# A change to a kernel

A Trainium2 kernel in raw Bass. Each change is traced through the code before it is run; then its result is given, and at the end why.

## The inputs

From the reference program:

~~~python
D_MODEL = 1024
BATCH = 1
SEQ = 256
DEPTH = 1
HEAD_DIM = 64
BRANCH_WIDTH = D_MODEL // 2
N_BRANCHES = 4
N_HEADS = BRANCH_WIDTH // HEAD_DIM
SSM_HEADS = N_HEADS
SSM_GROUPS = 2
SSM_STATE = 128
SSM_CONV = 4
SSM_CHUNK = 256
SSM_BC = SSM_GROUPS * SSM_STATE
SSM_CONV_DIM = BRANCH_WIDTH + 2 * SSM_BC
MOBA_BLOCK = 256
MOBA_TOPK = 3
MOBA_Q_CHUNK = 64
FOX_Q_BLOCK = 128
SWA_WINDOW = 128
SWA_KV_HEADS = 2
REL_BUCKETS = 32
REL_MAX_EXACT = REL_BUCKETS // 2
REL_MAX_DISTANCE = 1024
N_BIAS_HEADS = 2 * N_HEADS
D_FF = 256 * math.ceil(8 * D_MODEL / 3 / 256)
NORM_EPS = 1e-6
SPLIT_SIZES = (
    BRANCH_WIDTH,
    SSM_CONV_DIM,
    SSM_HEADS,
    3 * BRANCH_WIDTH,
    3 * BRANCH_WIDTH,
    N_HEADS,
    BRANCH_WIDTH,
    2 * SWA_KV_HEADS * HEAD_DIM,
    N_BRANCHES * D_MODEL,
)
D_IN_PROJ = sum(SPLIT_SIZES)
SPLIT_POINTS = [int(v) for v in np.cumsum(SPLIT_SIZES)[:-1]]
CHUNK = 64
Q_BLOCK = 128
N_MIX_HEADS = D_MODEL // HEAD_DIM
RWKV_DECAY_LORA = 64
def setup_inputs(seed=0):
    out = dict(first_inputs(seed))
    for name, value in second_inputs(seed + 1).items():
        if name != "x":
            out[name + "_2"] = value
    return out
def setup_inputs(seed=0):
    import zlib
    import numpy as np
    out = dict(_drawn_inputs(seed))
    spreads = {}
    factors = {'conv_b': 3.3,
     'sinks': 2.795,
     'rwkv_w2_2': 6.622,
     'rwkv_a0_2': 4.159,
     'rwkv_k_k_2': 118.866,
     'rwkv_k_a_2': 3.15,
     'rwkv_gn_g_2': 15.496,
     'rwkv_gn_b_2': 39.949,
     'mla_q_norm_g_2': 8.0,
     'mla_kv_norm_g_2': 8.0,
     'mla_q_qk_g_2': 8.0,
     'mla_k_qk_g_2': 8.0,
     'gdn_o_norm_g_2': 13.124,
     'ln_ffn_g_2': 3.564,
     'rwkv_r_k_2': 4.069}
    for name, (base, spread) in spreads.items():
        noise = np.random.default_rng([zlib.crc32(name.encode()), seed]).standard_normal(out[name].shape)
        drawn = base * np.exp(spread * noise) if base else spread * noise
        out[name] = jnp.asarray(drawn.astype(out[name].dtype))
    for name, factor in factors.items():
        out[name] = (out[name] * factor).astype(out[name].dtype)
    return out
~~~

## The kernel

This version passes the check below. Parts that the changes do not touch are left out, as marked.

~~~python
from contextlib import ExitStack
import concourse.bass as bass
from concourse import mybir
F32 = mybir.dt.float32
F32R = mybir.dt.float32r
I32 = mybir.dt.int32
ALU = mybir.AluOpType
ACT = mybir.ActivationFunctionType
AX_X = mybir.AxisListType.X
P = 128
S = 256
TT = S // P
D = 1024
KD = D // P
# ... lines 15 to 17 left out
EPS = 1e-6
# ... lines 19 to 23 left out
RH = 6
# ... lines 25 to 29 left out
CHUNKS += [("branch", i, 4 * D) for i in range(4)]
CHUNKS += [("out1", i, KD * 512) for i in range(2)]
CHUNKS += [("ffn1", i, KD * 512) for i in range(FF1_CHUNKS)]
CHUNKS += [("down1", i, min(4, FF1_KT - 4 * i) * D) for i in range((FF1_KT + 3) // 4)]
# ... lines 34 to 36 left out
CHUNKS += [("down2", i, 4 * D) for i in range(FF2_KT // 4)]
# ... lines 38 to 91 left out
def norm_fills(n):
    return [(("norm", n, b), 4 + b) for b in range(4)]
# ... lines 94 to 144 left out
def build(nc, x, weights, params, params2, consts, tables, rel_bias, norm_final, positions, table_dram, out):
    with ExitStack() as ctx:
# ... lines 147 to 149 left out
        def sem(name):
            if name not in sems:
                sems[name] = ctx.enter_context(nc.semaphore(name))
            return sems[name]
# ... lines 154 to 159 left out
        X = sb("X", [P, TT, D])
        HN = placed("HN", [P, TT, D])
        HT = placed("HT", [P, KD, S])
        STAT = sb("STAT", [P, 64])
# ... lines 164 to 169 left out
        NF = placed("NF", [P, D])
        SM8 = placed("SM8", [P, 1792])
        DECAY_PARTS = over("DECAY_PARTS", "SM8", 1280, [512])
# ... lines 173 to 181 left out
        OVER_HT, OVER_HN = over("OVER_HT", "HT", 0, [KD, S]), over("OVER_HN", "HN", 0, [KD, S])
        MIX_LOW = over("MIX_LOW", "ARENA", 17408, [KD, S])
        FIRST_HIGH, FIRST_LOW = over("FIRST_HIGH", "BIAS", 0, [KD, S]), over("FIRST_LOW", "BIAS", KD * S, [KD, S])
# ... lines 185 to 226 left out
        GT = area(0, TT, 4 * D)
# ... lines 228 to 246 left out
        SQA, SQB = area(0, 2, D), area(8192, 2, D)
# ... lines 248 to 304 left out
        def fill_out(ins, name):
            ins.then_inc(sem(f"fill_out{FILLS[FILL_AT[name]][1]}"), 1)
# ... lines 307 to 327 left out
        def piece_source(k):
            kind, i, j = PIECES[k]
            width = CHUNKS[CHUNK_AT[kind, i]][2]
            rows = {"branch": 4, "down1": width // D, "down2": width // D}.get(kind, KD)
# ... lines 332 to 410 left out
                    sp.dma_start(POS[:, :], positions).then_inc(sem("late_in"), 16)
                sp.dma_start(rings[k % NRING][:, 0:width], src).then_inc(sem(f"weights_in{k % NRING}"), 16)
            for b in range(3):
                wait_fill_out(sp, ("down2", b))
                tt, dc = divmod(b, 2)
                sp.dma_start(out[0, tt * P:(tt + 1) * P, dc * 512:(dc + 1) * 512],
                             X[:, tt, dc * 512:(dc + 1) * 512]).then_inc(sem("out_stored"), 16)
            for j in range(2):
                if j:
                    wait_fill_out(sp, ("down2", 3))
                else:
                    sp.wait_ge(sem("last_half"), 1)
                cols = slice(512 + j * S, 512 + (j + 1) * S)
                sp.dma_start(out[0, P:S, cols], X[:, 1, cols]).then_inc(sem("out_stored"), 16)
            sp.wait_ge(sem("out_stored"), 16 * 5)
        SUMSQ, MEANSQ, RMS, RSTD = [STAT[:, 2 * i:2 * i + 2] for i in range(4)]
        HALF_SUMS = STAT[:, 54:62].rearrange("p (q t c) -> p q t c", q=2, t=TT)
        TWO_SUMS, TWO_SCALES = [STAT[:, a:a + 4].rearrange("p (t q) -> p t q", t=TT) for a in (0, 4)]
        SPARE = STAT[:, 62:63]
        JUNK = {1: area(0, 4, 512), 4: area(8192, 4, 512)}
        JUNK2 = [area(9728, 512)] + [SM8[:, 512 * i:512 * (i + 1)] for i in range(2)]
        TOKEN_NORMS = {0: 0, 2: 1}
        HALF_RSTD = STAT[:, 44:46]
        NEGM, RSUM, RREC, ESINK = [STAT[:, 8 + 4 * i:12 + 4 * i].rearrange("p (u t) -> p u t", u=2) for i in range(4)]
        DTT = STAT[:, 24:40]
        NSINK = STAT[:, 40:48]
        LATENT = STAT[:, 40:44].rearrange("p (g t) -> p g t", g=2)
        EGC = STAT[:, 48:51]
        EALOG = STAT[:, 51:52]
        SMALL = [STAT[:, 52 + i:53 + i] for i in range(2)]
        QKSS = area(22500, 16)
        POSF = area(22516, 2)
        SPX, DECAY, ACUM, FCUM, SPT = [SM8[0:NH, a:b] for a, b in ((0, 512), (512, 768), (768, 1024), (1024, 1280), (1280, 1792))]
        BETA, GCUM, EGCUM, EKEND, GAX, GSPT, GLOG = [SM8[0:RH, a:b] for a, b in (
            (0, 256), (256, 512), (512, 768), (768, 896), (1024, 1280), (1280, 1536), (1536, 1792))]
        @block.tensor
        def _(pe):
# ... lines 448 to 454 stand in the diff
            def open_fill(name):
                f = state["fill"]
                assert FILLS[f][0] == name, (FILLS[f], name)
                b = FILLS[f][1]
                if FILL_USES[f]:
                    pe.wait_ge(sem(f"fill_out{b}"), FILL_USES[f])
                return BK[b]
            def open_halves(upper, lower):
                o = [open_fill(upper)]
                state["fill"] += 1
                o.append(open_fill(lower))
                state["fill"] -= 1
                return o
            def close_fill(ins):
                state["fill"] += 1
                ins.then_inc(sem("fills_written"), 1)
            def open_job(job):
                j = state["job"]
                assert JOBS[j] == job, (JOBS[j], job)
                if j >= 4:
                    pe.wait_ge(sem(f"job_out{j % 4}"), j // 4)
                return BK[j % 4]
            def close_job(ins):
                state["job"] += 1
                ins.then_inc(sem("jobs_written"), 1)
            def chunk(kind, i, k, n):
                slot, turn = weight_slots(kind, i)
                pe.wait_ge(sem(f"weights_in{slot}"), 16 * turn)
                return rings[slot][:, 0:k * n].rearrange("p (k n) -> p k n", k=k)
            def product_f(o, w, a, n=P, ks=range(KD)):
                for k in ks:
                    wait_operand(k)
                    ins = pe.matmul(o, w[:, k, a:a + n], HT[:, k, :], start=(k == 0), stop=(k == KD - 1))
                return ins
            def keep_running(n):
                j = state["job"]
                if j >= 4:
# ... lines 492 to 494 left out
            def norm_transposes(n, meanwhile):
                banks = []
                for b in range(4):
                    banks.append(open_fill(("norm", n, b)))
                    state["fill"] += 1
                for tt in range(TT):
                    keep_running(meanwhile[tt])
                    pe.wait_ge(sem(f"hn{tt}_ready"), TOKEN_NORMS[n] + 1)
                    for b in range(4):
                        if tt and b == 2:
                            pe.wait_ge(sem("hn1_second"), TOKEN_NORMS[n] + 1)
                        for j in range(2):
                            k = 2 * b + j
                            ins = pe.transpose(banks[b][:, j * S + tt * P:j * S + (tt + 1) * P],
                                               HN[:, tt, k * P:(k + 1) * P], ident)
                        if tt == TT - 1:
                            ins.then_inc(sem("fills_written"), 1)
                keep_running(meanwhile[TT])
                state["operand"] = ("norm", n)
# ... lines 514 to 525 left out
            def f_job_split(kind, i, j, high, low):
                w = split_piece(kind, i, j)
                o = open_job((kind, i, j))
                for t in range(2):
                    ins = product3(o[:, t * S:(t + 1) * S],
                                   [[part[:, k, t * P:(t + 1) * P] for k in range(KD)] for part in w],
                                   [[part[:, k, :] for k in range(KD)] for part in (high, low)])
                close_job(ins)
            def f_jobs_split(kind, i, high=OVER_HT, low=OVER_HN):
                for j in range(2):
                    f_job_split(kind, i, j, high, low)
# ... lines 537 to 542 left out
            def x_transposes(kind, norm, dc):
                for tt in range(TT):
                    wait_job_out(pe, (kind, dc, tt))
                for b in (2 * dc, 2 * dc + 1):
                    o = open_fill(("norm", norm, b))
# ... lines 548 to 557 left out
            def hidden_start(kind, norm, between):
                state["operand"] = ("norm", norm)
# ... lines 560 to 564 left out
                state["job"] += 1
                b = open_job((kind, 0, 1))
                state["job"] -= 1
# ... lines 568 to 573 left out
            def t_half(kind, i, j, high, low, ready=None, between=None):
                w = split_piece(kind, i, j)
                for tt in range(TT):
                    if j == 0:
                        o = open_job((kind, i, tt))
                        state["job"] += 1
                    else:
                        o = job_bank((kind, i, tt))
                    for n in range(4):
                        k = 4 * j + n
                        if ready:
                            ready(k)
                        ins = product3(o[:, :], [[part[:, k, tt * P:(tt + 1) * P]] for part in (high, low)],
                                       [[part[:, n, :]] for part in w], first=(k == 0), last=(k == KD - 1), at=k)
                    if j:
                        ins.then_inc(sem("jobs_written"), 1)
                    if between and tt == 0:
                        between()
                if j == 0:
                    ins.then_inc(sem("first_halves"), 1)
            def t_jobs_split(kind, i, high, low):
                for j in range(2):
                    t_half(kind, i, j, high, low)
            zeros = FIRST_LOW[:, 0, 0:P].bitcast(F32)
            pe.wait_ge(sem("zeros_ready"), 1)
            for _ in range(20):
                pe.matmul(BK[0][:, 0:P], zeros, zeros, start=True, stop=True)
            pe.wait_ge(sem("params_in"), 16 * 2)
            norm_transposes(0, (0, 0, 0))
            pe.wait_ge(sem("tables_in"), 16 * 2)
            o = open_fill(("table",))
            close_fill(pe.matmul(o[0:2 * NH, 0:384], RELB[:, :], tbl("onehot")[0:32, :], start=True, stop=True))
            keep_running(2)
            first = (FIRST_HIGH, FIRST_LOW)
            stream = [[part[:, k, :] for k in range(KD)] for part in first]
            w = piece_parts(0)
            o = open_job(("in1", 0, 0))
            def first_pass(a, b, ready):
                for k in range(KD):
                    ready(k)
                    pe.matmul(o[:, 0:S], w[b][:, k, 0:P], first[a][:, k, :], start=(k + a + b == 0),
                              stop=(b == 1 and k == KD - 1), skip_group_check=True)
                    for tt in range(TT):
                        ins = pe.matmul(o[:, S + tt * P:S + (tt + 1) * P], first[a][:, k, tt * P:(tt + 1) * P],
                                        w[b][:, k, P:2 * P], start=False, stop=(b == 1 and k == KD - 1),
                                        skip_group_check=True)
                return ins
# ... lines 621 to 628 stand in the diff
                if k % 4 == 0:
                    pe.wait_ge(sem("first_low_by_dve" if k else "first_low_by_pool"), 1)
            first_pass(0, 0, high_parts)
            first_pass(1, 0, low_operand)
            close_job(first_pass(0, 1, low_weights))
            w = split_piece("in1", 0, 1)
            o = open_job(("in1", 0, 1))
            close_job(product3(o[:, 0:S], [[part[:, k, :] for k in range(KD)] for part in w], stream))
            f_job_split("in1", 1, 0, *first)
            wait_fill_out(pe, ("table",))
            f_job_split("in1", 1, 1, *first)
            for i in (2, 3):
                f_jobs_split("in1", i, *first)
                if i == 2:
                    pe.wait_ge(sem("dt_ready"), 1)
                    o = open_fill(("dt_T",))
                    for tt in range(TT):
                        ins = pe.matmul(o[:, tt * NH:(tt + 1) * NH], SM8[0:NH, tt * P:(tt + 1) * P],
                                        ident[0:NH, 0:NH], start=True, stop=True)
                    close_fill(ins)
            f_jobs_split("in1", 4, *first)
            pe.wait_ge(sem("conv_done"), 8)
            for tt in range(TT):
                o = open_fill(("xs_T", tt))
                for k in range(4):
                    ins = pe.transpose(o[:, k * P:(k + 1) * P], XBC[:, k, tt * P:(tt + 1) * P], ident)
                close_fill(ins)
            for g in range(2):
                o = open_fill(("cb", g))
                pe.matmul(o[:, 0:S], XBC[:, 4 + g, 0:P], XBC[:, 6 + g, :], start=True, stop=True)
                close_fill(pe.matmul(o[:, S:384], XBC[:, 4 + g, P:S], XBC[:, 6 + g, P:S], start=True, stop=True))
            for i in range(5, 11):
                (t_jobs_split if ("in1", i) in TOKEN_CHUNKS else f_jobs_split)("in1", i, *first)
            def row_of(h, n, sign):
                a = ident if sign > 0 else negident[:, :]
                return a[0:NH, h:h + 1].to_broadcast([NH, n])
# ... lines 665 to 752 left out
            def gate_piece(p):
# ... lines 754 to 756 left out
                for tt in range(TT):
                    if j == 0:
                        o = open_job(("gate", i, tt))
                        state["job"] += (1 if tt == 0 else -1)
# ... lines 761 to 830 left out
            def down(kind, high, low, nk, ready, fills):
                o = [bank_of((fills, b)) for b in range(4)]
                for b in range(4):
                    f = FILL_AT[fills, b]
                    pe.wait_ge(sem(f"fill_out{FILLS[f][1]}"), FILL_USES[f])
                def part(c, k, b):
                    t, (tt, dc) = 2 * c + k, divmod(b, 2)
                    w = split_piece(kind, c // 2, c % 2)
                    return product3(o[b][:, :], [[part[:, t, tt * P:(tt + 1) * P]] for part in (high, low)],
                                    [[part[:, k, dc * 512:(dc + 1) * 512]] for part in w],
                                    first=(t == 0), last=(t == nk - 1))
                for c in range(nk // 2 - 2):
                    for k in range(2):
                        ready(2 * c + k)
                        for b in range(4):
                            ins = part(c, k, b)
                    ins.then_inc(sem(kind + "_pieces_read"), 1)
                ready(nk - 1)
                for b in range(4):
                    for c in (nk // 2 - 2, nk // 2 - 1):
                        for k in range(2):
                            ins = part(c, k, b)
                    close_fill(ins)
            def last_mix_transposes():
                pe.wait_ge(sem("mixed_by_dve"), 3)
                mix_transposes((2, 3))
            state["operand"] = ("mix_T",)
            t_half("out1", 0, 0, OVER_HT, MIX_LOW, between=last_mix_transposes)
            t_half("out1", 0, 1, OVER_HT, MIX_LOW)
            t_half("out1", 1, 0, OVER_HT, MIX_LOW)
            x_transposes("out1", 1, 0)
            t_half("out1", 1, 1, OVER_HT, MIX_LOW)
            b, w = hidden_start("ffn1", 1, ("out1", 1, 1))
            pe.wait_ge(sem("rms_ready"), 1)
            o = open_fill(("rms_row",))
            for tt in range(TT):
                ins = pe.matmul(o[:, tt * P:(tt + 1) * P], RSTD[:, tt:tt + 1].to_broadcast([P, P]), ident,
                                start=True, stop=True)
            close_fill(ins)
            close_job(hidden_tile(b, 1, w, 1, range(KD)))
# ... lines 871 to 877 stand in the diff
            for t in range(2):
                ins = product3(o[:, t * S:(t + 1) * S], [[part[:, k, t * P:(t + 1) * P] for k in range(KD)] for part in w],
                               [[part[:, k, :] for k in range(KD)] for part in stream2])
            close_job(ins)
            w = split_piece("in2", 0, 1)
            o = open_job(("in2", 0, 1))
            stream2_tiles = [[part[:, k, :] for k in range(KD)] for part in stream2]
            product3(o[:, 0:S], [[part[:, k, 0:P] for k in range(KD)] for part in w], stream2_tiles)
            close_job(product3(o[0:ROPE, S:2 * S], [[part[:, k, P:P + ROPE] for k in range(KD)] for part in w],
                               stream2_tiles))
            f_job_split("in2", 1, 0, *stream2)
            wait_job_out(pe, ("in2", 0, 0))
            wait_job_out(pe, ("in2", 0, 1))
            o = open_fill(("key_T",))
            for tt in range(TT):
                ins = pe.transpose(o[:, tt * ROPE:(tt + 1) * ROPE], KRT[:, tt * P:(tt + 1) * P], ident[0:ROPE, 0:ROPE])
            close_fill(ins)
            pe.wait_ge(sem("stream_by_act"), 1)
            o = open_fill(("mla_ss",))
            for n, tiles in enumerate(((0, 1), (2,))):
                for tt in range(TT):
                    for t in tiles:
                        ins = pe.matmul(o[:, 2 * n + tt:2 * n + tt + 1], SQM[:, t, tt * P:(tt + 1) * P], ones[:, 0:1],
                                        start=(t == tiles[0]), stop=(t == tiles[-1]))
            close_fill(ins)
            for tt in range(TT):
                o = open_fill(("mla_q", tt))
                for t in range(2):
                    ins = pe.matmul(o[:, 0:MH * QK], CQF[:, t, tt * P:(tt + 1) * P],
                                    prm2("uq", t * 384, 384), start=(t == 0), stop=(t == 1))
                close_fill(ins)
            for tt in range(TT):
                o = open_fill(("mla_kv", tt))
                close_fill(pe.matmul(o[:, :], CQF[:, 2, tt * P:(tt + 1) * P], prm2("ukv", 0, 512),
                                     start=True, stop=True))
            f_job_split("in2", 1, 1, *stream2)
# ... lines 914 to 1080 left out
            def outputs(names, parts, state_q, state):
                for o, t, last in tile_slots(names):
# ... lines 1083 to 1089 left out
                    for pb in (0, HD):
                        ins = pe.matmul(o[pb:pb + HD, P:2 * P], state[pb:pb + HD, t, :], state_q(t)[pb:pb + HD, :],
# ... lines 1092 to 1208 left out
            def inverse(fam, part, after=None):
# ... lines 1210 to 1249 left out
                assert FILLS[state["fill"]][0] == gate
# ... lines 1251 to 1268 left out
            def out2(dc, tt, ks):
                o = job_bank(("out2", dc, tt))
                for k in ks:
                    if k == 0:
                        assert open_job(("out2", dc, tt)) is o
                        state["job"] += 1
# ... lines 1275 to 1342 left out
        def _(act):
# ... lines 1344 to 1354 left out
            def half_squares(m, tt, dc):
                n = 2 * (2 * tt + dc)
                if m == 2:
                    if n >= 3:
                        act.wait_ge(sem("half_sums"), 4 + n - 2)
# ... lines 1360 to 1365 left out
                act.activation(junk, X[:, tt, cols], ACT.Square, accum_out=HALF_SUMS[:, 0, tt, dc:dc + 1])\
                    .then_inc(sem("half_sums"), 1)
                if m == 2:
                    if n >= 2:
                        act.wait_ge(sem("half_sums"), 4 + n - 1)
                    act.wait_ge(sem("x_gained"), 2 * tt + dc + 1)
                    act.activation(JUNK2[(n + 1) % 3], HN[:, tt, cols], ACT.Square, accum_out=HALF_SUMS[:, 1, tt, dc:dc + 1])\
                        .then_inc(sem("half_sums"), 1)
            def token_root(m, tt):
                n = 2 * TOKEN_NORMS[m] + tt
                act.wait_ge(sem("token_sums"), n + 1)
                if m == 2:
                    act.activation(TWO_SCALES[:, tt, :], TWO_SUMS[:, tt, :], ACT.Sqrt, scale=1.0 / D)\
                        .then_inc(sem("token_roots"), 1)
                else:
                    act.activation(RMS[:, tt:tt + 1], SUMSQ[:, tt:tt + 1], ACT.Sqrt, bias=SMALL[0], scale=1.0 / D)\
                        .then_inc(sem("token_roots"), 1)
            def scale_second(m):
                act.wait_ge(sem("token_scales"), 2 * TOKEN_NORMS[m] + 2)
                src, scale = (HN, TWO_SCALES[:, 1, 1:2]) if m == 2 else (X, RSTD[:, 1:2])
                act.activation(HN[:, 1, 512:D], src[:, 1, 512:D], ACT.Copy, scale=scale).then_inc(sem("hn1_second"), 1)
            def split_high(k):
                if k >= len(PIECES):
                    return
                kind, i, _ = PIECES[k]
                slot, turn = weight_slots(kind, i)
                if PIECES[k] == ("in1", 1, 0):
                    act.wait_ge(sem("second_weights_in"), 16)
                else:
                    act.wait_ge(sem(f"weights_in{slot}"), 16 * turn)
                if PIECES[k] == ("in2", 0, 0):
                    act.wait_ge(sem("hidden_split"), FF1_CHUNKS)
                elif PIECES[k] == ("in2", 0, 1):
                    fill_arrived(act, ("down1", 3))
                elif PIECES[k][0:2] in (("down1", 5), ("down2", 7)):
                    wait_piece_used(act, k - (3 if PIECES[k] in OWN_PARTS else 2))
                elif kind == "ffn2" and PIECES[k] in FIRST_HIDDEN:
                    wait_piece_used(act, PIECE_AT["out2", 1, 0])
                elif PIECES[k] in (("ffn1", 1, 0), ("ffn2", 1, 0)):
                    act.wait_ge(sem("first_hidden_read"), 1 if kind == "ffn1" else 2)
                elif PIECES[k] == ("in1", 2, 0):
                    wait_piece_used(act, PIECE_AT["in1", 0, 0])
                elif k >= 2 and kind != "out2" and PIECES[k] != ("in1", 1, 0):
                    wait_piece_used(act, k - 2)
                act.activation(like_source(piece_parts(k)[0], k), piece_source(k), ACT.Copy).then_inc(sem("pieces_high"), 1)
            def norm_gains(n, banks=range(4)):
                gain = [prm("norm_mix", 0, 8), prm("norm_ffn", 0, 8), prm("ln_mix", 0, 8), prm("ln_ffn", 0, 8)][n]
                high = (FIRST_HIGH, OVER_HT, IN2_HIGH, OVER_HT)[n]
                for b in banks:
# ... lines 1415 to 1422 stand in the diff
                if n >= 2:
                    act.wait_ge(sem(stage_readers[n - 2][0]), stage_readers[n - 2][1])
                stage_readers.append(reader)
                n = S if job == ("in2", 6, 0) else 2 * S
                act.activation(staged(job)[:, 0:n], o[:, 0:n], ACT.Copy)
                return o
            stage_readers = []
            def gate_high(p):
                if p >= len(GATE_PIECES):
                    return
                slot, turn = weight_slots("gate", GATE_PIECES[p][0])
                act.wait_ge(sem(f"weights_in{slot}"), 16 * turn)
                if p >= 2:
                    wait_gate_piece_used(act, p - 2)
                high, _, src = gate_parts(p)
                act.activation(high, src, ACT.Copy).then_inc(sem("gate_high"), 1)
            def conv_tap(n, release=True):
                job, half, _ = conv_tile(n)
                w, bias = conv_weights(n)
                if n in CONV_SPLITS:
                    split_high(CONV_SPLITS[n])
                o = stage(job, ("conv_sum", min(n + 2, 17))) if half == 0 else job_bank(job)
                if n >= 2:
                    act.wait_ge(sem("conv_done"), n - 1)
                src = o[:, half * S:(half + 1) * S]
                if n < 8:
                    ins = act.activation(ACC[:, n % 2, :], src, ACT.Identity, bias=bias, scale=w[3])
                else:
                    ins = act.activation(ACC[:, n % 2, :], src, ACT.Copy, scale=w[3])
                ins.then_inc(sem("conv_tap"), 1)
                if (half or job == ("in2", 6, 0)) and release:
                    act.wait_ge(sem("conv_tap"), n + 1)
                    act.sem_inc(sem(f"job_out{JOB_AT[job] % 4}"), 1)
            def conv_tanh(n):
                act.wait_ge(sem("conv_sum"), n + 1)
                act.activation(TH[:, n % 2, :], ACC[:, n % 2, :], ACT.Tanh).then_inc(sem("conv_tanh"), 1)
            def convs(first, last):
# ... lines 1460 to 1464 left out
            def take(job, dst, scale=1.0):
                o = job_arrived(act, job)
                job_out(act.activation(dst, o[:, :], ACT.Copy, scale=scale), job)
            def take_fill(name, dst, n, scale=1.0, rows=P):
                o = fill_arrived(act, name)
                fill_out(act.activation(dst, o[0:rows, 0:n], ACT.Copy, scale=scale), name)
# ... lines 1471 to 1479 left out
            for tt in range(TT):
                act.wait_ge(sem(f"x{tt}_in"), 16)
                act.activation(HN[:, tt, :], X[:, tt, :], ACT.Square, accum_out=SUMSQ[:, tt:tt + 1])\
                    .then_inc(sem("token_sums"), 1)
# ... lines 1484 to 1533 left out
            def take_probs_T(u):
# ... lines 1535 to 1539 left out
                act.activation(PT_[:, u % 2, :], probsT_bank(u)[:, 0:384], ACT.Copy).then_inc(sem("probsT_by_act"), 1)
# ... lines 1541 to 1567 left out
            def y_high(i):
                if i == 0:
                    wait_gate_piece_used(act, 30)
                    for b in range(2):
                        o = fill_arrived(act, ("y_T", 0, b))
                        for j in range(2):
                            ins = act.activation(YT_HIGH[0][:, 2 * b + j, :], o[:, j * S:(j + 1) * S], ACT.Copy,
# ... lines 1575 to 1582 left out
                act.activation(flat(YT_HIGH[i % 2]), flat(YB[i]), ACT.Copy).then_inc(sem("y_high"), 1)
# ... lines 1584 to 1591 left out
            def mix_high(banks):
                for b in banks:
                    o = fill_arrived(act, ("mix_T", b))
                    act.activation(flat(OVER_HT[:, 2 * b:2 * b + 2, :]), o[:, :], ACT.Copy)\
                        .then_inc(sem("operand_high"), 1)
# ... lines 1597 to 1617 left out
            act.activation(RMS, SUMSQ, ACT.Sqrt, bias=SMALL[0], scale=1.0 / D).then_inc(sem("rms_root"), 1)
            for c in range(FF1_CHUNKS):
# ... lines 1620 to 1627 left out
                act.activation(flat(HID1_HIGH[:, 2 * c:2 * c + 2, :]), HF1[:, c % 2, :], ACT.Copy)\
# ... lines 1629 to 1640 left out
            for k in range(KD):
                wait_fill_out(act, ("norm", 2, k // 2))
                o = bank_of(("norm", 2, k // 2))
                ins = act.activation(HT[:, k, :], o[:, k % 2 * S:(k % 2 + 1) * S], ACT.Copy, scale=prm("ln_mix", k))
# ... lines 1645 to 1648 left out
            for t in range(2):
                act.activation(CQF[:, t, :], o[:, t * S:(t + 1) * S], ACT.Copy, scale=prm2("q_norm", t))
# ... lines 1651 to 1654 left out
            act.activation(rows[HD:HD + 32, :], rows[0:32, :], ACT.Copy)
            act.activation(levels[HD:P, 0:5, 0:HD], levels[HD:P, 0:5, HD:P], ACT.Copy).then_inc(sem("selectors_by_act"), 1)
# ... lines 1657 to 1662 left out
            act.activation(CQF[:, 2, :], o[:, 0:S], ACT.Copy, scale=prm2("kv_norm"))
            act.activation(SQM[:, 2, :], o[:, 0:S], ACT.Square)
            job_out(act.activation(KRT, o[0:ROPE, S:2 * S], ACT.Copy), ("in2", 0, 1))
            warm_root()
            def shift_tiles(i, j, tiles):
# ... lines 1668 to 1673 left out
                act.activation(STG[:, k % 2, 0:n], o[:, 0:n], ACT.Copy)
                for n, rt in enumerate(tiles):
                    ins = act.activation(RZ[:, rt, :], o[:, n * S:(n + 1) * S], ACT.Copy, scale=one_minus_mu[:, rt:rt + 1])
# ... lines 1677 to 1682 left out
            for tt in range(TT):
                o = fill_arrived(act, ("mla_q", tt))
                fill_out(act.activation(flat(QM[:, tt * MH:(tt + 1) * MH, :]), o[:, 0:MH * QK], ACT.Copy,
# ... lines 1686 to 1706 left out
            for t in range(2):
                act.activation(RATES_HIGH[:, :, 32 * t:32 * t + RH], rates[:, :, 384 + RH * t:384 + RH * (t + 1)], ACT.Copy)\
# ... lines 1709 to 1768 left out
            for g in range(6):
# ... lines 1770 to 1772 left out
                act.activation(STRICT["rw"][:, 2 * g:2 * g + 2, :], o[:, :, 1, :], ACT.Copy).then_inc(sem("strict_by_act"), 1)
                fill_out(act.activation(MB[:, 2 * g:2 * g + 2, :], o[:, :, 0, :], ACT.Copy), ("by_b", g))
# ... lines 1775 to 1778 left out
            def inverse(fam, part, after=None):
# ... lines 1780 to 1786 left out
                for g in range(3):
                    o = fill_arrived(act, (fam, "p", LEVELS - 1, g))
                    fill_out(act.activation(flat(PMC[HD:P, 4 * g:4 * g + 4, :]), o[HD:P, 0:256], ACT.Copy),
                             (fam, "p", LEVELS - 1, g))
                act.wait_ge(sem("turned_by_dve"), 15 * turn + 15)
                act.activation(VD[fam][HD:P, :, :], UM[fam][HD:P, :, :], ACT.Copy).then_inc(sem("halves_by_act"), 1)
                part(LEVELS - 1)
                for g in range(3):
                    o = fill_arrived(act, (fam, "tt", LEVELS - 1, g))
                    fill_out(act.activation(flat(VD[fam][0:HD, 4 * g:4 * g + 4, :]), o[0:HD, 0:256], ACT.Copy, scale=-1.0),
                             (fam, "tt", LEVELS - 1, g))
                gate_tanh(turn + 1)
            def rwkv_between(lv):
# ... lines 1800 to 1802 left out
                elif lv == 5:
# ... lines 1804 to 1808 left out
                    for q in range(2):
                        half = slice(q * HD, (q + 1) * HD)
                        ins = act.activation(CORNERS[half], GAT[half, :, half], ACT.Copy)
                    ins.then_inc(sem("corners_by_act"), 1)
                elif lv == 6:
                    for n in range(6):
                        o = fill_arrived(act, ("gkk", n))
                        ins = act.activation(flat(STRICT["gd"][:, 2 * n:2 * n + 2, :]), o[:, 0:2 * P], ACT.Copy)
                        fill_out(ins, ("gkk", n))
            def delta_between(lv):
                if lv == 2:
                    take_fill(("sa", 1), SA[:, 1, :], 384)
                elif lv == 4:
                    act.activation(OVER_HN[:, 3:5, :], Y_MLA, ACT.Copy).then_inc(sem("y2_high"), 1)
            def delta_after(lv):
# ... lines 1824 to 1832 left out
                elif lv == 5:
                    act.wait_ge(sem("y2_ready"), 1)
                    act.activation(OVER_HN[:, 0:3, :], Y_RW, ACT.Copy).then_inc(sem("y2_high"), 1)
# ... lines 1836 to 1849 left out
            for c in range(2):
                wait_fill_out(act, ("o_r", c))
                act.activation(token_half(OVER_HN[:, 5:8, :], c), token_half(Y_GD, c), ACT.Copy).then_inc(sem("y2_high"), 1)
            for k in range(out2 + 3, out2 + 6):
                split_high(k)
            norm_gains(3, (0, 1))
            for tt in range(TT):
                half_squares(4, tt, 0)
            norm_gains(3, (2, 3))
            for tt in range(TT):
                half_squares(4, tt, 1)
            def hidden2_high(q):
                act.wait_ge(sem("hidden_ready"), FF1_CHUNKS + q + 1)
                act.activation(flat(HID2_HIGH[:, 2 * q:2 * q + 2, :]), HF2[:, q % 2, :], ACT.Copy)\
                    .then_inc(sem("hidden_high"), 1)
            for q in range(2 * FF2_CHUNKS):
                c, j = divmod(q, 2)
                split_high(PIECE_AT["ffn2", c, j] + 2)
                o = job_arrived(act, ("ffn2", c, j))
                if q >= 2:
                    act.wait_ge(sem("hidden_split"), FF1_CHUNKS + q - 1)
                job_out(act.activation(HF2[:, q % 2, :], o[:, :], ACT.Relu), ("ffn2", c, j))
                if q:
                    hidden2_high(q - 1)
            hidden2_high(q)
            for k in range(PIECE_AT["down2", 0, 0] + 2, len(PIECES)):
                split_high(k)
        @block.vector
        def _(dve):
            steps = [0]
            def link(ins):
                steps[0] += 1
                ins.then_inc(sem("dve_steps"), 1)
                dve.wait_ge(sem("dve_steps"), steps[0])
            def bc(ap, shape):
                return ap.to_broadcast(shape)
            def flat(t):
                return t.rearrange("p a b -> p (a b)")
# ... lines 1888 to 1899 stand in the diff
                    src, scale = HN, TWO_SCALES[:, tt, 1:2]
                else:
                    ins = dve.reciprocal(RSTD[:, tt:tt + 1], RMS[:, tt:tt + 1])
                    src, scale = X, RSTD[:, tt:tt + 1]
                ins.then_inc(sem("token_scales"), 1)
                dve.wait_ge(sem("token_scales"), n + 1)
                n = 512 if tt else D
                dve.tensor_scalar(HN[:, tt, 0:n], src[:, tt, 0:n], scale, None, ALU.mult).then_inc(sem(f"hn{tt}_ready"), 1)
            operand_parts = [0]
            def operand_high_arrived():
                operand_parts[0] += 1
                dve.wait_ge(sem("operand_high"), operand_parts[0])
            def split_low(k):
                if k >= len(PIECES):
                    return
                dve.wait_ge(sem("pieces_high"), k + 1)
                high, low = [like_source(part, k) for part in piece_parts(k)]
                dve.tensor_tensor(low, piece_source(k), high.bitcast(F32), ALU.subtract)\
                    .then_inc(sem("pieces_split"), 1)
            def norm_gains(n, banks=range(4)):
# ... lines 1920 to 1933 stand in the diff
            def minus_abs(src, t):
                dve.scalar_tensor_tensor(out=t, in0=src, scalar=-1.0, in1=src, op0=ALU.mult, op1=ALU.min)\
                    .then_inc(sem("sp_minus_abs"), 1)
            def softplus(k, src, t, dst):
                if k:
                    minus_abs(src, t)
                dve.wait_ge(sem("sp_exp"), k + 1)
                dve.tensor_scalar(t, t, 1.0, None, ALU.add).then_inc(sem("sp_exp1"), 1)
                dve.wait_ge(sem("sp_ln"), k + 1)
                link(dve.scalar_tensor_tensor(out=dst, in0=src, scalar=0.0, in1=t, op0=ALU.max, op1=ALU.add))
            def conv_taps(n):
                job, half, _ = conv_tile(n)
                w, _ = conv_weights(n)
                if n in CONV_SPLITS:
                    split_low(CONV_SPLITS[n])
                dve.wait_ge(sem("conv_tap"), n + 1)
                o = staged(job)[:, half * S:(half + 1) * S]
                for tap in (2, 1, 0):
                    d = 3 - tap
                    a = ACC[:, n % 2, d:S]
                    ins = dve.scalar_tensor_tensor(out=a, in0=o[:, 0:S - d], scalar=w[tap], in1=a,
                                                   op0=ALU.mult, op1=ALU.add)
                    if tap:
                        link(ins)
                ins.then_inc(sem("conv_sum"), 1)
            def conv_out(n):
                dve.wait_ge(sem("conv_tanh"), n + 1)
                dve.scalar_tensor_tensor(out=conv_tile(n)[2], in0=TH[:, n % 2, :], scalar=1.0, in1=ACC[:, n % 2, :],
                                         op0=ALU.add, op1=ALU.mult).then_inc(sem("conv_done"), 1)
            def convs(first, last):
                for n in range(first, last):
                    conv_taps(n)
                    if n > first:
                        conv_out(n - 1)
                conv_out(last - 1)
            dve.wait_ge(sem("params_in"), 16 * 2)
            dve.tensor_scalar(prm("conv_w", 0, 32), prm("conv_w", 0, 32), 0.5, None, ALU.mult)
# ... lines 1971 to 1977 left out
            (high, low), src = piece_parts(0), piece_source(0)
            for n in range(2):
                dve.wait_ge(sem(f"first_weights_in{n}"), 16)
                dve.tensor_copy(high[:, 4 * n:4 * n + 4, :], src[:, 4 * n:4 * n + 4, :]).then_inc(sem("first_high"), 1)
            norm_gains(0)
            dve.wait_ge(sem("first_high"), 2)
            dve.tensor_tensor(low[:, 4:8, :], src[:, 4:8, :], high[:, 4:8, :].bitcast(F32), ALU.subtract)\
# ... lines 1985 to 2039 left out
            def gate_low(p):
# ... lines 2041 to 2043 left out
                high, low, src = gate_parts(p)
                dve.tensor_tensor(low, src, high.bitcast(F32), ALU.subtract).then_inc(sem("gate_split"), 1)
# ... lines 2046 to 2101 left out
            def normalise_ssd(p):
# ... lines 2103 to 2106 left out
                elif p == 12:
                    dve.wait_ge(sem("ya_sums"), 2)
                    dve.tensor_scalar(MEANSQ, SUMSQ, 1.0 / BW, EPS, ALU.mult, ALU.add).then_inc(sem("ya_means"), 1)
# ... lines 2110 to 2149 left out
            def gated(i, j):
                dc, tt = divmod(j, 2)
                o = job_arrived(dve, ("branch", i, j))
                g = GT[:, tt, i * D + dc * 512:i * D + (dc + 1) * 512]
# ... lines 2154 to 2164 left out
            def mix_low(banks):
                for b in banks:
                    operand_high_arrived()
# ... lines 2168 to 2201 left out
            dve.wait_ge(sem("half_sums"), 4)
            dve.tensor_tensor(SUMSQ, HALF_SUMS[:, 0, :, 0], HALF_SUMS[:, 0, :, 1], ALU.add).then_inc(sem("rms_sums"), 1)
# ... lines 2204 to 2206 left out
            def hidden_low(high, low, tiles, src, n):
                dve.wait_ge(sem("hidden_high"), n + 1)
                dve.tensor_tensor(flat(low[:, tiles, :]), src, flat(high[:, tiles, :]).bitcast(F32), ALU.subtract)\
# ... lines 2210 to 2288 left out
            dve.tensor_scalar(LATENT[:, 0, :], o[:, 0:2], 1.0 / 256, EPS, ALU.mult, ALU.add)
            fill_out(dve.tensor_scalar(LATENT[:, 1, :], o[:, 2:4], 1.0 / 128, EPS, ALU.mult, ALU.add), ("mla_ss",))
# ... lines 2291 to 2311 left out
            dve.tensor_scalar(QKSS, QKSS, 1.0 / QK, EPS, ALU.mult, ALU.add).then_inc(sem("qk_means"), 1)
# ... lines 2313 to 2319 left out
            for n, (m, gain) in enumerate(((QM, "q_qk"), (KM, "k_qk"))):
                link(dve.tensor_tensor(m[:, :, :], m[:, :, :], bc(QKSS[:, 8 * n:8 * n + 8].unsqueeze(2), [P, 8, QK]),
                                       ALU.mult))
                link(dve.tensor_tensor(m[:, :, :], m[:, :, :], bc(prm2(gain, 0, QK).unsqueeze(1), [P, 8, QK]),
# ... lines 2324 to 2371 left out
            def delta_rule_rows(u):
# ... lines 2373 to 2389 left out
                elif u == NU + 3:
                    dve.wait_ge(sem("gdn_cumulated"), 1)
                    high = DECAY_PARTS[0:RH, 0:S]
                    link(dve.tensor_copy(high, GCUM))
                    dve.tensor_tensor(DECAY_PARTS[32:32 + RH, 0:S], GCUM, high.bitcast(F32), ALU.subtract)\
# ... lines 2395 to 2645 left out
            dve.wait_ge(sem("half_sums"), 16)
            link(dve.tensor_tensor(SUMSQ, HALF_SUMS[:, 0, :, 0], HALF_SUMS[:, 0, :, 1], ALU.add))
            link(dve.tensor_scalar(SUMSQ, SUMSQ, 1.0 / D, EPS, ALU.mult, ALU.add))
# ... lines 2649 to 2675 left out
        def _(pool):
# ... lines 2677 to 2682 left out
            (high, low), src = piece_parts(0), piece_source(0)
            pool.tensor_tensor(low[:, 0:4, :], src[:, 0:4, :], high[:, 0:4, :].bitcast(F32), ALU.subtract)\
# ... lines 2685 to 2774 left out
def kernel(**inputs):
# ... lines 2776 to 2785 left out
    dq = splits["dq"].reshape(D, 2, 4, HD).transpose(0, 2, 1, 3).reshape(D, 512)
    bq, bk, bv = np.split(splits["b"], 3, axis=1)
    cq, ck, cv = np.split(splits["c"], 3, axis=1)
    pad = np.zeros((D, 88), w.dtype)
# ... lines 2790 to 2855 left out
    after = np.where(key >= t, 0.0, NEG)
# ... lines 2857 to 2872 left out
    args.append(nc.dram_tensor("out_dram", (1, S, D), F32, kind="ExternalOutput").ap())
# ... lines 2874 to 2876 left out
~~~

## The check

Each version is built for the chip and then run in the instruction-level simulator with its race detector on. The run must end, and the outputs must be finite and agree with the reference within bounds. A version can fail by a data race, a semaphore race, a deadlock, NaN or inf, wrong values, a read of memory that it has not written, or a refusal by the build. The simulator fills memory that was never written with NaN and refuses most reads of bytes that still belong to an earlier tile.

## Change 1, to the kernel above

~~~diff
--- before.py
+++ after.py
@@ -448,7 +448,9 @@
             state = {"fill": 0, "job": 0, "operand": None}
             def wait_operand(k):
                 if state["operand"] is not None:
-                    if k % 2 == 0:
+                    if k % 2 == 0 and state["operand"][0] == "norm":
+                        pe.wait_ge(sem("operand_low"), 4 * state["operand"][1] + k // 2 + 1)
+                    else:
                         wait_fill_out(pe, (*state["operand"], k // 2))
                     if k == KD - 1:
                         state["operand"] = None
@@ -621,8 +623,7 @@
             def high_parts(k):
                 if k % 4 == 0:
                     pe.wait_ge(sem("first_high"), k // 4 + 1)
-                if k % 2 == 0:
-                    pe.wait_ge(sem("operand_high"), k // 2 + 1)
+                pe.wait_ge(sem("operand_high" if k % 2 else "operand_first"), k // 2 + 1)
             def low_operand(k):
                 wait_operand(k)
             def low_weights(k):
@@ -871,7 +872,7 @@
             for i in range(1, FF1_CHUNKS):
                 f_jobs_split("ffn1", i)
             down("down1", HID1_HIGH, HID1_LOW, FF1_KT, lambda t: pe.wait_ge(sem("hidden_split"), t // 2 + 1), "down1")
-            norm_transposes(2, (4, 7, 5))
+            norm_transposes(2, (4, 3, 2))
             stream2 = (IN2_HIGH, IN2_LOW)
             w = split_piece("in2", 0, 0)
             o = open_job(("in2", 0, 0))
@@ -1415,8 +1416,8 @@
                     o = fill_arrived(act, ("norm", n, b))
                     for j in range(2):
                         k = 2 * b + j
-                        ins = act.activation(high[:, k, :], o[:, j * S:(j + 1) * S], ACT.Copy, scale=gain[:, k:k + 1])
-                    ins.then_inc(sem("operand_high"), 1)
+                        act.activation(high[:, k, :], o[:, j * S:(j + 1) * S], ACT.Copy, scale=gain[:, k:k + 1])\
+                            .then_inc(sem("operand_high" if j else "operand_first"), 1)
             def stage(job, reader):
                 o = job_arrived(act, job)
                 n = len(stage_readers)
@@ -1888,12 +1889,15 @@
             def token_scale(m, tt):
                 n = 2 * TOKEN_NORMS[m] + tt
                 if m == 2:
+                    two = TWO_SUMS[:, tt, :]
+                    dve.wait_ge(sem("half_sums"), 4 + 4 * tt + 3)
+                    link(dve.scalar_tensor_tensor(out=two[:, 0:1], in0=HALF_SUMS[:, 0, tt, 0:1], scalar=D * EPS,
+                                                  in1=HALF_SUMS[:, 0, tt, 1:2], op0=ALU.add, op1=ALU.add))
+                    link(dve.scalar_tensor_tensor(out=two[:, 1:2], in0=two[:, 0:1], scalar=EPS,
+                                                  in1=HALF_SUMS[:, 1, tt, 0:1], op0=ALU.mult, op1=ALU.add))
                     dve.wait_ge(sem("half_sums"), 4 + 4 * (tt + 1))
-                    two = TWO_SUMS[:, tt, :]
-                    link(dve.tensor_tensor(two, HALF_SUMS[:, :, tt, 0], HALF_SUMS[:, :, tt, 1], ALU.add))
-                    link(dve.tensor_scalar(two[:, 0:1], two[:, 0:1], D * EPS, None, ALU.add))
-                    dve.scalar_tensor_tensor(out=two[:, 1:2], in0=two[:, 0:1], scalar=EPS, in1=two[:, 1:2],
-                                             op0=ALU.mult, op1=ALU.add).then_inc(sem("token_sums"), 1)
+                    dve.tensor_tensor(two[:, 1:2], two[:, 1:2], HALF_SUMS[:, 1, tt, 1:2], ALU.add)\
+                        .then_inc(sem("token_sums"), 1)
                 dve.wait_ge(sem("token_roots"), n + 1)
                 if m == 2:
                     ins = dve.reciprocal(TWO_SCALES[:, tt, :], TWO_SCALES[:, tt, :])
@@ -1920,14 +1924,20 @@
                 gain = [prm("norm_mix", 0, 8), prm("norm_ffn", 0, 8), prm("ln_mix", 0, 8), prm("ln_ffn", 0, 8)][n]
                 high, low = {0: (FIRST_HIGH, FIRST_LOW), 2: (IN2_HIGH, IN2_LOW)}.get(n, (OVER_HT, OVER_HN))
                 for b in banks:
-                    operand_high_arrived()
                     o = fill_arrived(dve, ("norm", n, b))
                     for j in range(2):
                         k = 2 * b + j
+                        if j:
+                            operand_high_arrived()
+                        else:
+                            dve.wait_ge(sem("operand_first"), 4 * n + b + 1)
                         ins = dve.scalar_tensor_tensor(out=low[:, k, :], in0=o[:, j * S:(j + 1) * S],
                                                        scalar=gain[:, k:k + 1], in1=high[:, k, :].bitcast(F32),
                                                        op0=ALU.mult, op1=ALU.subtract)
-                    fill_out(ins, ("norm", n, b))
+                        if j:
+                            fill_out(ins, ("norm", n, b))
+                        else:
+                            ins.then_inc(sem("operand_low"), 1)
             def take(job, dst, scale=1.0):
                 o = job_arrived(dve, job)
                 job_out(dve.tensor_scalar(dst, o[:, :], scale, None, ALU.mult), job)
~~~

### Trace

1. The hunks, in order.
- `wait_operand`: for a "norm" operand, even k waits on `operand_low` and odd k on the fill's release. For other operands, every k waits on the release.
- `high_parts`: even k waits on `operand_first`, odd k on `operand_high`.
- `norm_transposes(2, (4, 3, 2))`: fewer filler matmuls.
- ACT `norm_gains`: each of the two activations on a bank now increments, `operand_first` for j=0 and `operand_high` for j=1.
- DVE `token_scale`, m == 2: sums reordered around two `half_sums` waits, touching STAT columns 0 to 3.
- DVE `norm_gains`: j=0 waits on `operand_first`, j=1 on `operand_high`. j=0 increments `operand_low`, j=1 releases the fill.

2. `wait_operand`, norm 0. Even k=0 waits for `operand_low` >= 1, k=2 for 2, k=6 for 4. DVE increments it once per bank at j=0, after writing `low[:, 2b, :]`. Odd k=1 waits for the release of ("norm", 0, 0), which DVE posts after `low[:, 1, :]`. For norm 1 the thresholds are 5 to 8, for norm 2 9 to 12, for norm 3 13 to 16. Each norm adds four, so they match if every norm goes through DVE `norm_gains`. Some of those calls are in lines left out. For ("mix_T",) every k repeats a wait that was already made at the even k, which is harmless.

3. Does PE read a high tile too early? In the first pass, k=0 needs `high[:, 0, :]`, and `operand_first` >= 1 is posted by the j=0 activation that writes it. k=1 needs `operand_high` >= 1, posted by j=1. At k=6 and k=7 the values are 4 and 4. Both semaphores are raised by ACT. For later norms, the low tile's completion implies the high tile, because DVE waited on the matching semaphore before reading `high[:, k, :]`. Closed.

4. Counter bookkeeping on DVE. `operand_high_arrived()` runs once per bank, now at j=1. `operand_high` is still raised once per bank, and mix_T adds its own in `mix_high`, so `operand_parts` stays in step. `operand_first` is raised only by `norm_gains` in the printed lines, so 4*n + b + 1 gives 1..4, 5..8, 9..12, 13..16. Could a cycle arise? ACT's j=1 does not wait for DVE, and DVE's j=0 waits only for ACT's j=0 and the fill. No cycle.

5. `token_scale`, tt=0. ACT's order in `half_squares(2, ...)` is X dc0, HN dc0, X dc1, HN dc1, taking `half_sums` to 5, 6, 7, 8. The wait for 7 covers HALF_SUMS[0,0,0], [1,0,0] and [0,0,1], exactly what the two linked instructions read. The wait for 8 precedes the read of [1,0,1]. For tt=1 the values are 11 and 12, likewise. ACT is strict FIFO by the Trainium skill's TensorE page, and it is the only printed incrementer.

6. Values in `token_scale`. two0 = H00 + D*EPS + H01, and two1 = two0*EPS + H10, then + H11. This equals the old expression up to rounding. Each dependent DVE step is separated by `link`, and the last one increments `token_sums`, on which `token_root` waits. The operands are [P, 1] columns in SBUF, legal for DVE. Closed.

7. Fillers. The list is indexed by 0, 1 and `TT` = 2, and (4, 3, 2) has three entries. The matmuls go to a job bank under the unchanged `keep_running`, whose body is partly left out. Only the count falls, so no new access appears.

8. The bank itself. Take ("norm", 0, 0), one fill bank of 512 fp32. `o[:, 0:S]` is columns 0 to 255 and `o[:, S:2*S]` is 256 to 511, both on all 128 partitions of the same 2 KiB bank. Before, DVE called `operand_high_arrived()` before either read, and `operand_high` was raised only after ACT's second activation. ACT's reads of the bank were therefore complete before any DVE read.

9. After the change, ACT's j=0 completes and raises `operand_first` to 1. ACT's next instruction reads `o[:, S:2*S]` with no wait of its own. DVE passes `dve.wait_ge(sem("operand_first"), 1)` and reads `in0=o[:, 0:S]`. What orders this DVE read against ACT's j=1 read? `operand_high` is awaited only before DVE's j=1, and ACT waits on nothing from DVE. The two reads are unordered and naturally start together. The same holds for bank b=3 and for every norm.

10. Is a pair of reads on disjoint columns a conflict? The Trainium skill's PSUM page says two different engines on one bank and 32-partition quadrant collide. It names ScalarE reads with VectorE reads and disjoint columns too, with wrong data for the readers. No quadrant split helps here, since both reads span all four.

11. Printed code nearby keeps such pairs apart. ACT's second read of the norm 2 banks, into `HT`, first makes `wait_fill_out(act, ("norm", 2, k // 2))`, so it follows DVE's reads though neither writes the bank. `conv_tap` has DVE read a `staged` copy in SBUF while ACT reads the job bank. The new overlap has no such guard.

12. Forecast. Counts, values and tile readiness hold. The fault met first should be at the first norm's bank: an ACT read of columns 256 to 511 and a DVE read of columns 0 to 255 in one bank, unordered, a PSUM bank conflict. The remaining doubt is whether the detector reports read against read; if it does not, everything else traced points to a pass.

Verdict before the run: it fails with a data race (chance of passing: 30 in 100).

### Result

The version failed with a data race.

~~~text
PsumBankConflict: PSUM bank conflict (core 0): DVE READ(bank4) and the earlier Activation READ(bank4) both use PSUM bank 4, partitions 0-31, and nothing orders them: the earlier instruction is Activation instruction #14 and engine DVE is only synchronized with Activation instructions through #13.
Prior Instruction I-7405 : ACT Activation out=[dt.float32r@FIRST_HIGH_60_set+256:[[2048, 128], [1, 256]]] in=[dt.float32@bank4_set+256:[[512, 128], [1, 256]], 0, dt.float32@PRM_set+1:[[95, 128], [1, 1]], 0] func=ActivationFunctionType.Copy  update:S[operand_high]++1
Current Instruction I-8804 : DVE TensorScalarPtr wait:S[operand_first]>=1 out=[dt.float32r@FIRST_LOW_61_set:[[2048, 128], [1, 256]]] in=[dt.float32@bank4_set:[[512, 128], [1, 256]], dt.float32@PRM_set:[[95, 128], [1, 1]], dt.float32@FIRST_HIGH_60_set:[[2048, 128], [1, 256]]] op0=AluOpType.mult reverse0=False op1=AluOpType.subtract reverse1=False apply_transpose=False is_tensor_scalar_addr=False is_scalar_tensor_tensor=True is_tensor_tensor_scan=False negate_second_output=False  update:S[operand_low]++1
~~~

## Trying a fix

Step 9 found this: DVE I-8804, released by `operand_first` >= 1, reads bank4 unordered with ACT I-7405, whose `operand_high` increment comes too late. The repair must await `operand_high` before DVE's j=0 read; the shared loop mends every bank and norm, keeping PE's finer signals.

~~~diff
--- before.py
+++ after.py
@@ -1925,11 +1925,8 @@
                 high, low = {0: (FIRST_HIGH, FIRST_LOW), 2: (IN2_HIGH, IN2_LOW)}.get(n, (OVER_HT, OVER_HN))
                 for b in banks:
+                    operand_high_arrived()
                     o = fill_arrived(dve, ("norm", n, b))
                     for j in range(2):
                         k = 2 * b + j
-                        if j:
-                            operand_high_arrived()
-                        else:
-                            dve.wait_ge(sem("operand_first"), 4 * n + b + 1)
                         ins = dve.scalar_tensor_tensor(out=low[:, k, :], in0=o[:, j * S:(j + 1) * S],
                                                        scalar=gain[:, k:k + 1], in1=high[:, k, :].bitcast(F32),
~~~

Both DVE reads of a bank now follow both ACT reads of it, while PE still waits on `operand_first` and `operand_low` tile by tile. `operand_high_arrived()` still counts once per bank, so no threshold moves, and ACT never waits on DVE in that loop, so no cycle arises. The remaining risk is a left-out caller that invokes `wait_operand` for even k only, or a fault in `token_scale` that the conflict hid; both look unlikely. Chance of passing: 85 in 100.

The patched version passed the check.

The run confirms that the conflict is gone and that nothing behind it fails in the simulator; the patched version was not run on a chip. The patch cures the fault. The word "must" in the plan was too strong: an ACT wait for `operand_low` before its j=1 read, which was not tried, would also order the pair. The patch gives up DVE's early j=0 subtraction beside ACT's j=1 read, and keeps `operand_first` and `operand_low` for PE. "every bank and norm" leans on DVE calls in left-out lines. No hunk was tested alone.

## Why change 1 failed

The deciding rule comes from the Trainium skill's PSUM page and the message: two engines must not use one bank and quadrant at once, two reads on disjoint columns included. Before the change, one `operand_high` wait ahead of both DVE reads kept them apart.

A chip would be harmed where the reads overlap: the page measured `PSUM_COLLISION` and wrong data for such reads.

The trace in hindsight. The forecast was right. Step 9 decided it by asking what orders DVE's j=0 read against ACT's j=1 read, and step 10 supplied the rule.

Step 2 is false in "every k repeats a wait that was already made at the even k": for mix_T the first wait on each bank is made at its even k and repeats nothing; the wait at the odd k repeats it.

Step 12's doubt, whether read against read is reported, is settled: it is. Steps 2, 5 and 7 leaned on left-out lines for the remaining `norm_gains` calls, the `half_squares` call order and the `keep_running` body. The patched version keeps the `operand_low` waits, PE's `operand_first` waits, the new `token_scale` sums and the shorter fillers, and passed the simulator with them together.

To carry over. When a semaphore between two of TensorE, ScalarE and VectorE is split so that the consumer starts after part of the work on a PSUM bank, check whether a producer instruction that no wait orders against the consumer still touches that bank and quadrant. Disjoint columns and read-only access do not make the overlap safe.
